# A change to a kernel

A Trainium2 kernel in Tile. Each change is traced through the code before it is run; then its result is given, and at the end why.

## The inputs

From the reference program:

~~~python
D_MODEL = 1024
BATCH = 1
SEQ = 256
DEPTH = 2
HEAD_DIM = 64
N_HEADS_A = 8
N_HEADS_B = 8
N_HEADS_C = 8
N_HEADS_D = 8
MOBA_BLOCK = 256
MOBA_TOPK = 3
MOBA_Q_CHUNK = 32
DILATED_BRANCHES = ((128, 1), (512, 4), (2048, 16))
Q_BLOCK = 128
MLA_Q_RANK = 256
MLA_KV_RANK = 256
MLA_NOPE_DIM = 64
MLA_ROPE_DIM = 32
MLA_V_DIM = 64
ROPE_THETA = 10000.0
REL_BUCKETS = 32
REL_MAX_DIST = 2048
D_FF = 2816
CONV_WIDTH = 3
NORM_EPS = 1e-6
N_EVEN = (DEPTH + 1) // 2
N_ODD = DEPTH // 2
AB_IN = 3 * HEAD_DIM * (N_HEADS_A + N_HEADS_B)
AB_OUT = HEAD_DIM * (N_HEADS_A + N_HEADS_B)
CD_IN = MLA_Q_RANK + MLA_KV_RANK + MLA_ROPE_DIM + 3 * HEAD_DIM * N_HEADS_D
CD_OUT = MLA_V_DIM * N_HEADS_C + HEAD_DIM * N_HEADS_D
N_META = 16
EPS = 1e-6
A_HEADS = 4
A_HEAD_DIM = 64
A_WIDTH = A_HEADS * A_HEAD_DIM
A_DECAY_RANK = 64
A_ICLR_RANK = 64
A_GATE_RANK = 128
A_GN_EPS = 64e-5
A_DECAY_SCALE = 0.6065306597126334
A_TOTAL = 3 * A_WIDTH + 2 * A_DECAY_RANK + 2 * A_ICLR_RANK + A_GATE_RANK
def setup_inputs(seed=0):
    out = dict(first_inputs(seed))
    for name, value in second_inputs(seed + 1).items():
        if name != "x":
            out[name + "_2"] = value
    return out
def setup_inputs(seed=0):
    import zlib
    import numpy as np
    out = dict(_drawn_inputs(seed))
    spreads = {}
    factors = {'mla_q_norm_g': 8.0,
     'ffn_conv_b': 2.738,
     'rw_gn_g_2': 5.429,
     'rw_gn_b_2': 5.88,
     'gl_norm_g_2': 5.336,
     'norm2_g_2': 3.317,
     'final_g_2': 2.76}
    for name, (base, spread) in spreads.items():
        noise = np.random.default_rng([zlib.crc32(name.encode()), seed]).standard_normal(out[name].shape)
        drawn = base * np.exp(spread * noise) if base else spread * noise
        out[name] = jnp.asarray(drawn.astype(out[name].dtype))
    for name, factor in factors.items():
        out[name] = (out[name] * factor).astype(out[name].dtype)
    return out
~~~

## The kernel

This version passes the check below. Parts that the changes do not touch are left out, as marked.

~~~python
import numpy as np
L, S, D, KD = 272, 256, 1024, 8
FF, FFE, NE, CAP = 2816, 1408, 16, 34
def _c(a):
    return np.ascontiguousarray(a)
def _cols(v):
    return np.asarray(v).reshape(-1, 128).T
def _slab(w):
    k, n = w.shape
    return w.reshape(k // 128, 128, n).transpose(1, 0, 2)
def _chunks(w, groups):
    return np.concatenate([_slab(w[:, g]).reshape(128, -1) for g in groups], axis=1)
# ... lines 13 to 38 left out
    return _c(np.concatenate(arrs, axis=1))
def constants():
# ... lines 41 to 64 left out
    oh = np.zeros((32, 384), f32)
    ok = (d >= 0) & (d < S)
    oh[_t5_bucket(np.maximum(d, 0)), np.arange(384)] = ok
    base_a = np.where(ok, 0.0, -1e30)
    mult = (d <= 128).astype(int) + ((d % 4 == 0) & (d <= 512)) + ((d % 16 == 0) & (d <= 2048))
# ... lines 70 to 89 left out
    for dd in range(2):
        f = (lambda a, b: a < b) if dd == 0 else (lambda a, b: a > b)
        g = (lambda a, b: a <= b) if dd == 0 else (lambda a, b: a >= b)
        parts = [g(pq, q64), f(pq, q64)]
# ... lines 94 to 103 left out
    for n in range(5):
        items.append((f"lv{n}", np.where(rev, lv[n, 1], lv[n, 0])))
    items.append(("id32", r32 == q[None]))
    t = np.arange(320)
    items.append(("gs", np.tile(np.concatenate([t % 64 != 0, t % 64 != 63]), (128, 1))))
    out["cst_2"] = _pack(C2, items)
    return out
# ... lines 111 to 117 stand in the diff
    A["xT"] = _c(_slab(_c(x.T)).reshape(128, -1))
    A["metaT"] = _c(_slab(_c(I["meta_2"].T)).reshape(128, -1))
    A["cT"] = _c(_cols(I["c"][0]))
    A["relT"] = _c(I["rel_bias"].T)
    v = []
    for l in range(2):
        v += [_cols(I["ada_b"][l]), _cols(I["mix_pre_g"][l]), _cols(I["mix_post_g"][l]), _cols(I["ffn_pre_g"][l]),
              _cols(I["ffn_post_g"][l])]
        v += [_cols(I["ffn_conv_w"][l][j]) for j in range(3)] + [_cols(I["ffn_conv_b"][l])]
    v += [_cols(I["mla_q_norm_g"][0]), _cols(I["mla_kv_norm_g"][0])]
    A["vec1"] = _c(np.concatenate(v, 1))
    v = []
    for l in range(2):
        g64 = np.asarray(I["gl_norm_g_2"][l])
        v += [_cols(I["norm1_g_2"][l]), _cols(I["rw_shift_2"][l][0]), _cols(I["rw_shift_2"][l][1])]
        v += [_cols(I["rw_w0_2"][l][d]) for d in range(2)] + [_cols(I["rw_a0_2"][l][d]) for d in range(2)]
        v += [_cols(I[n][l]) for n in ("rw_k_k_2", "rw_k_a_2", "rw_r_k_2", "rw_gn_g_2", "rw_gn_b_2", "df_subln_g_2")]
        v += [_cols(I["gl_gate_b_2"][l][d]) for d in range(2)] + [np.concatenate([g64, g64])[:, None]]
        v += [_cols(I["norm2_g_2"][l])]
    v += [_cols(I["final_g_2"])]
    A["vec2"] = _c(np.concatenate(v, 1))
    A["dlam"] = _c(np.broadcast_to(np.asarray(I["df_lam_2"]).reshape(1, 512), (128, 512)))
    sw = []
    for l in range(2):
        gate = np.zeros((128, 256), np.float32)
        for d in range(2):
# ... lines 144 to 150 stand in the diff
    w = lambda n: np.asarray(I[n])[0]
    A["ab_in"] = _c(w("ab_w_in").reshape(8, 128, 6, 512).transpose(2, 1, 0, 3).reshape(6, 128, 4096))
    A["ab_out"] = _c(w("ab_w_out").reshape(8, 128, 2, 512).transpose(2, 1, 0, 3).reshape(2, 128, 4096))
    A["cd_out"] = _c(w("cd_w_out").reshape(8, 128, 2, 512).transpose(2, 1, 0, 3).reshape(2, 128, 4096))
    ci = w("cd_w_in")
    main = np.concatenate([ci[:, :512], ci[:, 544:]], 1)
    A["cd_in"] = _c(main.reshape(8, 128, 4, 512).transpose(2, 1, 0, 3).reshape(4, 128, 4096))
    A["cd_kr"] = _c(_slab(np.concatenate([ci[:, 512:544], ci[:, 528:544], ci[:, 512:528]], 1)).reshape(128, 512))
    uq = w("mla_w_uq").reshape(256, 8, 96)
    uq = np.concatenate([uq, uq[:, :, 80:96], uq[:, :, 64:80]], 2).reshape(256, 1024)
    A["uqkv"] = _c(np.concatenate([_slab(uq).reshape(128, -1), _slab(w("mla_w_ukv")).reshape(128, -1)], 1))
    up = np.asarray(I["ffn_w_up"])
# ... lines 163 to 170 left out
    A["w_in2"] = _c(np.stack([_chunks(np.asarray(I["w_in_2"][l]), W2_GROUPS) for l in range(2)]))
    A["w_out2"] = _c(np.asarray(I["w_out_2"]).reshape(2, 8, 128, 2, 512)[:, MIX_ORDER].transpose(0, 3, 2, 1, 4)
                     .reshape(2, 2, 128, 4096))
    eg = [_r(0, 512), _r(512, 1024), _r(1024, 1408)]
    for n in ("1", "3"):
        e = np.asarray(I[f"e_w{n}_2"]).reshape(2, NE, 8, 128, FFE).transpose(0, 1, 3, 2, 4)
        o = np.empty((2, NE, 128, 8 * FFE), np.float32)
        off = 0
        for g in eg:
            m = 8 * len(g)
            o[..., off:off + m] = e[..., g].reshape(2, NE, 128, m)
            off += m
# ... lines 183 to 188 stand in the diff
WA = 3.0
WB = 2.0
TURNS = 1
DW = 1
SQ = 4
LAG = 4
LT = 1
# ... lines 196 to 219 left out
OP = mybir.AluOpType
AX = mybir.AxisListType
EPS = 1e-6
# ... lines 223 to 246 left out
        for _ in range(TURNS * len(self.q)):
# ... lines 248 to 259 left out
        if gen is not None and gen in self.q:
            self.q.remove(gen)
            self.q.appendleft(gen)
        while self.q and (gen is None or gen in self.q):
# ... lines 264 to 267 left out
class Kit:
    def __init__(self, ctx, tc, A, O):
        self.tc, self.nc, self.A, self.O, self.ctx = tc, tc.nc, A, O, ctx
# ... lines 271 to 274 left out
        self.ps = ctx.enter_context(tc.tile_pool(name="ps", bufs=8, space=bass.MemoryType.PSUM))
# ... lines 276 to 280 left out
        self.ident = self.cst("ident")
        self.ones = self.cst("ones")
# ... lines 283 to 287 left out
    def cst(self, name):
        o, n = CA[name]
        return self.ca[:, o:o + n]
    def bank(self, name="bank"):
        return self.ps.tile([128, 512], F32, name=name, tag="bank")
    def load(self, src, n=4096):
# ... lines 294 to 297 left out
        self.last = self.nc.sync.dma_start(out=t[:, :n], in_=src)
        return t
    def mm(self, out, lhsT, rhs, start=True, stop=True):
        self.nc.tensor.matmul(out, lhsT, rhs, start=start, stop=stop, skip_group_check=True)
    def mm3(self, out, a, b, start=True, stop=True):
        self.mm(out, a[0], b[0], start, False)
        self.mm(out, a[0], b[1], False, False)
        self.mm(out, a[1], b[0], False, stop)
# ... lines 306 to 313 left out
    def units(self, thunks, ahead=1):
        todo, ready = deque(thunks), deque()
        while todo or ready:
            while todo and len(ready) <= ahead:
                src = todo.popleft()()
                ready.append(self.split(src, src.shape[1]))
            yield ready.popleft()
    def cols(self, src, ms, nk=KD, width=512):
# ... lines 322 to 327 left out
    def rows(self, src):
        box = []
        def one(i):
            if not box:
                box.append(self.load(src))
            return box[0].rearrange("p (k n) -> p k n", k=KD)[:, 2 * i:2 * i + 2]
        return [lambda i=i: one(i) for i in range(4)]
    def tr(self, out, in_, n=None):
        k = in_.shape[0]
        self.nc.tensor.transpose(out, in_, self.ident[:k, :k] if n is None else n)
    def tr_mm(self, out, in_, n):
        self.mm(out, in_, n)
    def rstd(self, ps_cols, n, scale, eps=EPS):
        nc = self.nc
        v = self.tiny.tile([128, 24], F32, name="rv")
        nc.vector.tensor_scalar(v[:, :n], ps_cols, scale, eps, op0=OP.mult, op1=OP.add)
# ... lines 344 to 349 stand in the diff
    T0 = 16
    two = lambda t: (t[0], t[1])
    with ExitStack() as cx:
        K.hl = cx.enter_context(tc.tile_pool(name="hl1", bufs=HL1))
# ... lines 354 to 356 left out
        v1 = P1.tile([128, A["vec1"].shape[1]], F32, name="v1")
# ... lines 358 to 360 left out
        work = cx.enter_context(tc.tile_pool(name="wk1", bufs=1))
# ... lines 362 to 389 left out
        def need(l, third):
            g = ADA.get((l, third))
            if g is not None and (l, third) not in MOD:
                if g in fill.q:
                    fill.finish(g)
                else:
                    for _ in g:
                        pass
# ... lines 398 to 402 left out
            return t
        def gate_gain(l, g, s, name):
# ... lines 405 to 430 stand in the diff
                nc.vector.scalar_tensor_tensor(t, x[:, k, T0:], gs[:, k:k + 1], bc, op0=OP.mult, op1=OP.mult)
                nc.scalar.activation(hT[0][:, k], t, AF.Identity, bias=sh[:, k:k + 1])
# ... lines 433 to 440 left out
        def post_norm(st, z, last=False):
            fill(100.0)
            with tc.high_priority(offset=HP1):
                bc = scale_of(st)
                st = K.bank()
                for p in range(4):
                    zs = z[:, 2 * p:2 * p + 2]
                    nc.vector.tensor_tensor(zs, zs, bc[:, None, :].to_broadcast([128, 2, S]), op=OP.mult)
# ... lines 449 to 456 stand in the diff
        def fm(us, hT, emit, n=4, nk=KD):
            for i in range(0, n, 2):
                ps = K.bank()
                if i == 0:
                    w = [next(us), next(us)]
                    for k in range(nk):
                        for a in range(2):
                            K.mm3(ps[:, a * S:a * S + S], (w[a][0][:, k], w[a][1][:, k]), (hT[0][:, k], hT[1][:, k]),
                                  k == 0 and a == 0, k == nk - 1)
                    yield 0.654 * nk
# ... lines 467 to 519 left out
        def pv_heads(h, pr, v, heads, hh, o_ps):
            nk = h + 1
# ... lines 522 to 567 left out
        def even_mixer(hT, oT, cy, bias):
            P = cy.enter_context(tc.tile_pool(name="even", bufs=1))
# ... lines 570 to 601 left out
        def odd_mixer(hT, oT, cy, c1v):
            P = cy.enter_context(tc.tile_pool(name="odd", bufs=1))
# ... lines 604 to 626 left out
            def stick_b(h, G, zs, az):
                m, nk = G * 128, h + 1
# ... lines 629 to 637 left out
            def stick_c(h, js, hh, at, o_ps):
                nk, G = h + 1, len(js)
# ... lines 640 to 651 left out
            def mla_projs():
# ... lines 653 to 655 left out
                def wu(f):
                    if not wbox:
                        wbox.append(K.load(A["uqkv"]))
# ... lines 659 to 663 left out
                                      [:, :, 512 * g:512 * g + 512]) for g in range(2)]
                us = K.units(th)
# ... lines 666 to 675 stand in the diff
                        nc.vector.tensor_scalar(cr[:, c], pv[:, m], v1[:, og + c:og + c + 1], None, op0=OP.mult)
                yield from fm(us, hT, emit)
                w = next(us)
# ... lines 679 to 690 stand in the diff
                nc.vector.tensor_tensor(kf[64:96], t1[:, 0:1].to_broadcast([32, 8, S]),
                                        t1[:, 1:2].to_broadcast([32, 8, S]), op=OP.add)
                yield None
                bc = K.bank()
# ... lines 695 to 701 stand in the diff
                    nc.scalar.activation(cn[0][:, c], cr[:, c], AF.Copy)
                    nc.vector.tensor_tensor(cn[1][:, c], cr[:, c], cn[0][:, c].bitcast(F32), op=OP.subtract)
                yield None
                cq = [t[:, 0:2] for t in cn]
                for g in range(2):
                    w = next(us)
                    for i in range(2):
                        ps = K.bank()
                        for m in range(2):
                            c0 = 256 * i + 128 * m
                            for k in range(2):
                                K.mm3(ps[:, m * S:m * S + S], (w[0][:, k, c0:c0 + 128], w[1][:, k, c0:c0 + 128]),
                                      (cq[0][:, k], cq[1][:, k]), k == 0, k == 1)
                        pv = ps.rearrange("p (m t) -> p m t", m=2)
                        gs = slice(4 * g + 2 * i, 4 * g + 2 * i + 2)
# ... lines 717 to 725 left out
                for c0 in (0, 64):
                    src = ukv(wbox[0])[:, :, :, c0:c0 + 64]
# ... lines 728 to 759 left out
            def z_of(i):
                h, js = STEPS[i]
                G = len(js)
# ... lines 763 to 802 left out
        def conv_ffn(l, hT, gp, cy):
            P = cy.enter_context(tc.tile_pool(name="ffn", bufs=1))
# ... lines 805 to 807 left out
            NC_ = 22
# ... lines 809 to 838 left out
            gs = {}
# ... lines 840 to 883 left out
            last = [(next(us), gs.pop(c)) for c in range(NC_ - LT, NC_)]
# ... lines 885 to 891 left out
        def bias_table(BP, BG, BD):
# ... lines 893 to 900 left out
            gs = BG.tile([16, 384], F32, name="gs")
# ... lines 902 to 907 left out
            src = bass.AP(tensor=ap.tensor, offset=ap.offset, ap=[[1, 128], [384, 16], [1, 256]])
            return hk, src
        for l in range(2):
            with ExitStack() as cm:
# ... lines 912 to 914 left out
                with ExitStack() as cy:
                    MIXW[0] = cy.enter_context(tc.tile_pool(name="mixw", bufs=4))
                    K.widen(cy, f"wm{l}", (EXM0, 0)[l])
                    if l == 0:
                        BP = cy.enter_context(tc.tile_pool(name="bpre", bufs=1))
                        BD = cy.enter_context(tc.tile_pool(name="bdr", bufs=1, space=bass.MemoryType.DRAM))
                        with tc.tile_pool(name="bg", bufs=1) as BG:
# ... lines 922 to 924 left out
                    if l == 0:
                        nst = K.bank()
# ... lines 927 to 929 left out
                    with tc.high_priority(offset=HP1):
                        bc = scale_of(nst)
# ... lines 932 to 949 left out
                src = A["ab_out" if l == 0 else "cd_out"]
                us = K.units(K.cols(src[0], range(4)) + K.cols(src[1], range(4)))
                fill.add(ADA[l, 2])
                nst = out_proj(us, oT, gp, cm.enter_context(tc.tile_pool(name="zp", bufs=1)))
            tap(f"xm{l}", x)
            with ExitStack() as cy:
# ... lines 956 to 959 left out
                with tc.high_priority(offset=HP1):
                    bc = scale_of(nst)
# ... lines 962 to 964 left out
                pre_norm(hT, bc, gs_f, MOD[l, 1][:, 8:16])
                nst = conv_ffn(l, hT, gp_f, cy)
                if l == 0:
                    fill.add(ADA[1, 1])
            tap(f"xf{l}", x)
# ... lines 970 to 980 stand in the diff
    DEC = 0.6065306597126334
    with ExitStack() as c2x:
        P2 = c2x.enter_context(tc.tile_pool(name="p2", bufs=1))
        v2 = P2.tile([128, A["vec2"].shape[1]], F32, name="v2")
# ... lines 985 to 988 left out
        def derive(l, T):
# ... lines 990 to 1000 left out
            ls = T.tile([128, 2, 64], F32, name="lsc")
            for i in range(2):
                nc.vector.tensor_tensor_reduce(ls[:, i], dl[:, 128 * i:128 * i + 64], dl[:, 128 * i + 64:128 * i + 128],
# ... lines 1004 to 1011 left out
            return hw, oma, lam, sbl, sc_
# ... lines 1013 to 1020 stand in the diff
            b = K.bank()
            for t, r, n, c0 in TT3:
                K.tr(b[:, c0:c0 + n], col(t, r).to_broadcast([n, 128]), K.ident if t < 2 else K.ident[96:128, 96:128])
            return b[:, 0:L]
        def bcast_pair(pool, cols):
            w = pool.tile([128, 3, 2, 64], F32, name="bcw")
            nc.vector.tensor_copy(w, cols[:, :, :, None].to_broadcast([128, 3, 2, 64]))
            b = K.bank()
            for t, r, n, c0 in TT3:
                K.tr(b[:, c0:c0 + n], w[r, t].rearrange("p a b -> p (a b)"), K.ident if t < 2 else K.ident[96:128, 96:128])
            return b[:, 0:L]
        def proj(w, c0, n, uT, width):
            ps = K.bank()
            for k in range(KD):
# ... lines 1035 to 1041 stand in the diff
                nc.scalar.activation(dst[0][:, k], t, AF.Copy)
                (nc.gpsimd if k % 3 == 1 else nc.vector).tensor_tensor(dst[1][:, k], t, dst[0][:, k].bitcast(F32),
                                                                        op=OP.subtract)
        def proj3(w, n, uT):
            ps = K.bank()
            for k in range(KD):
                K.mm3(ps[:n, :L], (w[0][:, k], w[1][:, k]), (uT[0][:, k], uT[1][:, k]), k == 0, k == KD - 1)
            return ps
        def mixer(l, mixT, cm, nst):
            H = [slice(0, 64), slice(64, 128)]
            ch = lambda t: t.rearrange("p (c t) -> p c t", t=64)
            c5 = lambda t: t.rearrange("p (c n) -> p c n", c=5)
            M = cm.enter_context(tc.tile_pool(name="mx", bufs=1))
            c2 = M.tile([128, CONST["cst_2"].shape[1]], F32, name="c2")
            nc.sync.dma_start(out=c2, in_=A["cst_2"])
            sw = M.tile([128, 1024], F32, name="sw")
# ... lines 1058 to 1062 left out
            P = cm.enter_context(tc.tile_pool(name="mxp", bufs=1))
# ... lines 1064 to 1068 left out
            gate = P.tile([128, 2, L], F32, name="gate")
# ... lines 1070 to 1083 left out
            def project(R, U, DF, box):
                uT = [U.tile([128, KD, L], F32R, name=f"u{i}") for i in range(2)]
# ... lines 1086 to 1094 left out
                nts = R.tile([128, 3, L], F32, name="nts", tag="SK0")
# ... lines 1096 to 1184 left out
                for hp in range(2):
                    nc.vector.tensor_scalar(kk[:, hp, :L], kT[:, hp, :L], vec(l, "kk", 1, hp), None, op0=OP.mult)
                    sq = R.tile([128, L], F32, name="sqh", tag="og")
# ... lines 1188 to 1194 left out
                for hp in range(2):
                    bc = bcast_pair(R, kr_[:, :12].rearrange("p (t c) -> p t c", t=3)[:, :, 2 * hp:2 * hp + 2])
# ... lines 1197 to 1213 left out
            def directed(R, d, hp, rT, kT, kk, wd, ad, kds):
# ... lines 1215 to 1233 left out
                last = 63 if d == 0 else 0
# ... lines 1235 to 1261 left out
            def gla_decay(R, gq, gk, gad):
                f5 = five(R)
                la, ab = [f5[0], f5[2]], [f5[3], f5[4]]
# ... lines 1265 to 1276 left out
                for d in range(2):
# ... lines 1278 to 1285 left out
                    last = 63 if d == 0 else 0
# ... lines 1287 to 1303 left out
            def chains(R, hp, ob, W_):
# ... lines 1305 to 1329 left out
                T = tl("T", [10, 32], 2)
# ... lines 1331 to 1354 left out
                for lv in range(1, 5):
# ... lines 1356 to 1378 left out
                    T = Tn
# ... lines 1380 to 1382 left out
                ab = [(2, 3), (1, 0)]
# ... lines 1384 to 1472 left out
            def close(R, hp, ob):
# ... lines 1474 to 1487 left out
                bc = bcast_pair(R, r[:, :6].rearrange("p (t c) -> p t c", t=3))
# ... lines 1489 to 1492 left out
            def gla(G):
# ... lines 1494 to 1554 left out
                for hp in range(3):
                    if hp < 2:
# ... lines 1557 to 1568 left out
                        sq = G.tile([128, L], F32, name="gab", bufs=2)
                        nc.scalar.activation(sq, og[:, hp], AF.Square)
                    if hp > 0:
                        h = hp - 1
                        bc = bcast_pair(G, rs[h][:, :6].rearrange("p (t c) -> p t c", t=3))
# ... lines 1574 to 1582 left out
            def diff(E, box):
# ... lines 1584 to 1640 left out
                def sums(h):
                    st = K.bank()
                    sq = E.tile([128, L], F32, name="dsq")
                    nc.scalar.activation(sq, og[:, h], AF.Square)
                    for t, t0 in enumerate((0, 128, 144)):
                        K.mm(st[:, t:t + 1], sq[:, t0:t0 + 128], K.ones[:, 0:1])
                    return K.rstd(st[:, :3], 3, 1.0 / 128)
                def scaled(h, r):
                    bc = bcast_tok(lambda t, p: r[p, t:t + 1], 128)
# ... lines 1650 to 1652 left out
                work = items + ["end"]
# ... lines 1654 to 1683 left out
            with ExitStack() as cr:
                R = cr.enter_context(tc.tile_pool(name="rw", bufs=1))
# ... lines 1686 to 1689 left out
                with ExitStack() as cu:
# ... lines 1691 to 1693 left out
                    U = cu.enter_context(tc.tile_pool(name="mxu", bufs=1))
# ... lines 1695 to 1698 left out
                    fill.finish(box["others"])
                    K.hl = None
# ... lines 1701 to 1707 stand in the diff
                def w_out(c0, n, k0, nk):
                    def f():
                        if not slabs:
# ... lines 1711 to 1783 stand in the diff
                nc.vector.tensor_tensor(aff_s, lv, m[:, :, None].to_broadcast([128, 3, 16]), op=OP.subtract)
                nc.scalar.activation(aff_s, aff_s, AF.Exp)
                s = X.tile([128, 3], F32, name="rsum")
                nc.vector.tensor_reduce(s, aff_s, axis=AX.X, op=OP.add)
                nc.vector.reciprocal(s, s)
                nc.vector.tensor_tensor(aff_s, aff_s, s[:, :, None].to_broadcast([128, 3, 16]), op=OP.mult)
                pa = K.bank()
                K.tr(pa[0:16, 0:128], aff_s[:, 0])
# ... lines 1792 to 1806 stand in the diff
                    src = affT if rnd == 0 else wk
                    nc.vector.max(t8, src)
                    if rnd < 4:
# ... lines 1810 to 1815 stand in the diff
                nc.vector.tensor_tensor_scan(cq, one, gt, 0.0, op0=OP.mult, op1=OP.add)
                nc.vector.tensor_scalar(eq, affT, v34, None, op0=OP.is_equal)
# ... lines 1818 to 1860 stand in the diff
                    w1 = K.load(A["ew1"][l, e, :, off:off + 8 * n], 8 * n)
# ... lines 1862 to 1864 left out
                    for k in range(KD):
                        for i, w in enumerate((w1, w3)):
                            K.mm(pu[64 * i:64 * i + CAP, :n], xs[:, e // 4 % 2, k, CAP * (e % 4):CAP * (e % 4) + CAP], w[:, k * n:(k + 1) * n], start=k == 0,
                                 stop=k == KD - 1)
                    hb = hid[turn[0] % 3]
                    turn[0] += 1
                    nc.scalar.activation(hb[0:CAP, :n], pu[0:CAP, :n], AF.Copy)
                    nc.vector.tensor_copy(hb[64:64 + CAP, :n], pu[64:64 + CAP, :n])
                    pt = K.bank()
                    nf = n // 128
                    for f in range(nf):
                        K.tr(pt[:, 128 * f:128 * f + 128], hb[:, 128 * f:128 * f + 128])
                    pv = pt[:, :n].rearrange("p (f c) -> p f c", f=nf)
# ... lines 1878 to 1883 stand in the diff
                    for f in range(n):
                        for i in range(2):
                            K.mm(py[64 * i:64 * i + CAP, :], hT[:, f0 + f], w[:, f * 1024 + 512 * i:f * 1024 + 512 * i + 512],
                                 start=f0 + f == 0, stop=f0 + f == 10)
                ys = Y.tile([128, 512], F32, name="ys")
                nc.scalar.activation(ys[0:CAP], py[0:CAP], AF.Copy)
                nc.vector.tensor_copy(ys[64:64 + CAP], py[64:64 + CAP])
                for k in range(KD):
                    i = k // 4
                    r = slice(64 * i, 64 * i + CAP)
                    pc = K.bank()
# ... lines 1895 to 1903 stand in the diff
                one_expert(e)
            return nst
# ... lines 1906 to 1918 stand in the diff
                K.widen(ce, f"wx2{l}", EXTRA2)
                K.turn = 0
                tap(f"hm{l}", x)
                st = experts(l, ce, mixT, swr, st)
            tap(f"he{l}", x)
# ... lines 1924 to 1930 stand in the diff
                if k % 4 == 3:
# ... lines 1932 to 1935 left out
        K = Kit(ctx, tc, A, O)
        quiet = lambda name, t: None
        second_block(K, quiet, first_block(K, quiet))
def kernel(**inputs):
    import concourse.bacc as bacc
    from concourse.bass_utils import run_bass_kernel_spmd
    nc = bacc.Bacc("TRN2", target_bir_lowering=False, num_devices=1)
    arrays = {f"in_{k}": v for k, v in prep({k: np.asarray(v) for k, v in inputs.items()}).items()}
    A = {k[3:]: nc.dram_tensor(k, v.shape, F32, kind="ExternalInput").ap() for k, v in arrays.items()}
# ... lines 1945 to 1950 left out
~~~

## The check

Each version is built for the chip and then run in the instruction-level simulator with its race detector on. The run must end, and the outputs must be finite and agree with the reference within bounds. A version can fail by a data race, a semaphore race, a deadlock, NaN or inf, wrong values, a read of memory that it has not written, or a refusal by the build. The simulator fills memory that was never written with NaN and refuses most reads of bytes that still belong to an earlier tile. Tile gives a tile its slot at its first write; tiles of one tag take their slots in the order in which the code first writes them, while other ready work may be reordered; a deadlock over slots is found when the kernel is built. The race detector takes semaphore waits and drains, with what follows from them, as order. Queue order serves between TensorE's matmuls and transposes, except in the row-tile case below; on another engine it does not order a compute instruction's write after an earlier compute instruction's read, whatever the distance. It also counts as data races, when nothing orders them, two engines on one PSUM bank and 32-partition quadrant, reads included; two matmuls from different row tiles of one tiling mode into one bank and quadrant; and two Pool instructions in which different Q7 cores both read or both write the same 16 partitions, the cores being counted from each operand's start partition. A wait on an engine's compute instruction covers its earlier compute instructions. Most reads of SBUF or PSUM bytes last written under another tensor's name are refused, padding included.

## Change 1, to the kernel above

~~~diff
--- before.py
+++ after.py
@@ -111,7 +111,7 @@
 CONST = constants()
 V1 = dict(ada=0, mpre=48, mpost=56, fpre=64, fpost=72, cw=80, cb=212, n=256)
 V2 = dict(n1=0, sh=8, w0=26, a0=30, kk=34, ka=36, rk=38, gng=40, gnb=42, sub=44, gb=45, gn=47, n2=48, n=56)
-SW = dict(wup=0, aup=256, gup=512, gate=768, router=1024, n=1152)
+SW = dict(wup=0, aup=256, gup=512, gate=768, router=1024, sel=1168, n=1184)
 def prep(I):
     A = dict(CONST)
     x = np.asarray(I["x"])[0]
@@ -144,7 +144,8 @@
             gate[16 * d:16 * d + 16, 128 * d:128 * d + 128] = I["gl_gate_up_2"][l][d]
         sw.append(np.concatenate([np.asarray(I["rw_w_up_2"][l]).reshape(128, 256),
                                   np.asarray(I["rw_a_up_2"][l]).reshape(128, 256), I["rw_g_up_2"][l], gate,
-                                  _slab(np.asarray(I["router_2"][l])).reshape(128, -1)], 1))
+                                  _slab(np.asarray(I["router_2"][l])).reshape(128, -1), np.zeros((128, 16), np.float32),
+                                  np.tile(np.eye(32, 16, dtype=np.float32), (4, 1))], 1))
     A["sw"] = _c(np.stack(sw))
     A["ada"] = _c(np.asarray(I["ada_w"]).reshape(2, 4, 2, 128, 3, 2048).transpose(0, 4, 1, 3, 2, 5)
                   .reshape(2, 3, 4, 128, 4096))
@@ -183,6 +184,7 @@
         A[f"ew{n}"] = o
     A["ew2"] = _c(np.asarray(I["e_w2_2"]).reshape(2, NE, 11, 128, D).transpose(0, 1, 3, 2, 4))
     return A
+OX = 2
 FD = 3.0
 FG = 0.1
 FB = 0.1
@@ -344,6 +346,15 @@
         r = self.tiny.tile([128, 24], F32, name="rr")
         nc.gpsimd.tensor_tensor(r[:, :n], v[:, :n], self.cst("half")[:, :n], op=OP.pow)
         return r
+    def add_squares(self, st, k, sq):
+        j = 32 * (k % 4)
+        self.mm(st[j:j + 32, :sq.shape[1]], self.ones[:, 0:32], sq, start=k < 4, stop=k >= 4)
+    def token_sums(self, st, tiles, g4):
+        self.nc.scalar.activation(g4, st[:, :g4.shape[1]], AF.Copy)
+        out = self.bank()
+        for t, t0 in enumerate(tiles):
+            self.mm(out[:, t:t + 1], g4[:, t0:t0 + 128], self.ones[:, 0:1], start=t == 0)
+        return out
 def first_block(K, tap):
     tc, nc, A, fill = K.tc, K.nc, K.A, K.fill
     x = K.x
@@ -405,26 +416,25 @@
             t = P1.tile([128, KD], F32, name=name)
             nc.vector.tensor_tensor(t, s, vec(l, g, 8), op=OP.mult)
             return t
-        def sums(st, sq, first, last):
-            for h in range(2):
-                K.mm(st[:, h:h + 1], sq[:, 128 * h:128 * h + 128], K.ones[:, 0:1], start=first and h == 0, stop=last)
         def spread(r):
             bc = K.bank()
             for h in range(2):
                 K.tr(bc[:, 128 * h:128 * h + 128], r[:, h:h + 1].to_broadcast([128, 128]), K.ident)
             return bc[:, 0:S]
+        def squares():
+            return work.tile([128, 2, S], F32, name="sq2", bufs=SQ)
         def pair_sums(st, p, src, dve=False):
-            sq = work.tile([128, 2, S], F32, name="sq2", bufs=SQ)
+            sq = squares()
             if dve:
                 nc.vector.tensor_tensor(sq, src, src, op=OP.mult)
             else:
                 nc.scalar.activation(sq, src, AF.Square)
             for i in range(2):
-                sums(st, sq[:, i], p == i == 0, p == 3 and i == 1)
+                K.add_squares(st, 2 * p + i, sq[:, i])
         def x_pair(p):
             return x[:, 2 * p:2 * p + 2, T0:]
         def scale_of(st):
-            return spread(K.rstd(st[:, 0:2], 2, 1.0 / D))
+            return spread(K.rstd(K.token_sums(st, (0, 128), squares()[:, 0])[:, 0:2], 2, 1.0 / (32 * D)))
         def pre_norm(hT, bc, gs, sh):
             for k in range(KD):
                 t = work.tile([128, S], F32, name="h0", bufs=3)
@@ -449,8 +459,8 @@
                     (nc.vector if p % 2 == 1 else nc.gpsimd).tensor_tensor(x_pair(p), x_pair(p), zs, op=OP.add)
                     if last:
                         for k in (2 * p, 2 * p + 1):
-                            sq = work.tile([128, 2, S], F32, name="sq2", bufs=SQ).rearrange("p a b -> p (a b)")[:, :L]
-                            square_sums(K, sq, st, k, k == 0, k == KD - 1)
+                            sq = squares().rearrange("p a b -> p (a b)")[:, :L]
+                            square_sums(K, sq, st, k)
                     else:
                         pair_sums(st, p, x_pair(p))
             return st
@@ -666,10 +676,9 @@
                 og = 2 * V1["n"]
                 cr = WO.tile([128, 4, S], F32, name="cr")
                 sq = []
-                st = K.bank("mst")
                 def emit(i, ps):
                     pv = ps.rearrange("p (m t) -> p m t", m=2)
-                    sq.append(work.tile([128, 2, S], F32, name="sq2", bufs=SQ))
+                    sq.append(squares())
                     nc.scalar.activation(sq[i], pv, AF.Square)
                     for m in range(2):
                         c = 2 * i + m
@@ -679,12 +688,15 @@
                 kp = K.bank()
                 for k in range(KD):
                     K.mm3(kp[:64, :S], (w[0][:, k], w[1][:, k]), (hT[0][:, k], hT[1][:, k]), k == 0, k == 7)
+                p4, st = K.bank(), K.bank()
                 for c in range(4):
-                    for h in range(2):
-                        K.mm(st[:, 2 * (c // 2) + h:2 * (c // 2) + h + 1], sq[c // 2][:, c % 2, 128 * h:128 * h + 128],
-                             K.ones[:, 0:1], start=c == 0 and h == 0, stop=c % 2 == 1)
+                    K.mm(p4[32 * c:32 * c + 32, :S], K.ones[:, 0:32], sq[c // 2][:, c % 2])
+                g4 = squares()[:, 0]
+                nc.scalar.activation(g4, p4[:, :S], AF.Copy)
+                for h in range(2):
+                    K.mm(st[:, 2 * h:2 * h + 2], g4[:, 128 * h:128 * h + 128], K.cst("hb"), start=h == 0)
                 yield 4.0
-                r = K.rstd(st[:, 0:4], 4, 1.0 / 256)
+                r = K.rstd(st[:, 0:4], 4, 1.0 / (32 * 256))
                 t1 = WO.tile([32, 2, S], F32, name="kr1", bufs=1)
                 nc.vector.tensor_tensor(t1[:, 0], kp[0:32, :S], rope[0:32], op=OP.mult)
                 nc.vector.tensor_tensor(t1[:, 1], kp[32:64, :S], rope[32:64], op=OP.mult)
@@ -695,7 +707,7 @@
                 for part in range(2):
                     for h in range(2):
                         c = 2 * part + h
-                        K.tr(bc[:, 128 * c:128 * c + 128], r[:, c:c + 1].to_broadcast([128, 128]), K.ident)
+                        K.tr(bc[:, 128 * c:128 * c + 128], r[:, 2 * h + part:2 * h + part + 1].to_broadcast([128, 128]), K.ident)
                 for c in range(4):
                     b = bc[:, S * (c // 2):S * (c // 2) + S]
                     nc.vector.tensor_tensor(cr[:, c], cr[:, c], b, op=OP.mult)
@@ -970,11 +982,9 @@
         fill.finish()
         K.hl = None
         return nst
-def square_sums(K, sq, st, k, first, last):
-    nc = K.nc
-    nc.scalar.activation(sq, K.x[:, k], AF.Square)
-    for t, t0 in enumerate((0, 128, 144)):
-        K.mm(st[:, t:t + 1], sq[:, t0:t0 + 128], K.ones[:, 0:1], start=first and t == 0, stop=last)
+def square_sums(K, sq, st, k):
+    K.nc.scalar.activation(sq, K.x[:, k], AF.Square)
+    K.add_squares(st, k, sq)
 def second_block(K, tap, st=None):
     tc, nc, A, fill = K.tc, K.nc, K.A, K.fill
     x = K.x
@@ -1013,8 +1023,8 @@
         lam_init = lambda l: 0.8 - 0.6 * math.exp(-0.3 * l)
         with tc.tile_pool(name="p2d", bufs=1) as T2:
             derived = [derive(l, T2) for l in range(2)]
-        def token_scale(st):
-            r = K.rstd(st[:, 0:3], 3, 1.0 / D)
+        def token_scale(st, g4):
+            r = K.rstd(K.token_sums(st, (0, 128, 144), g4)[:, 0:3], 3, 1.0 / (32 * D))
             return bcast_tok(lambda t, p: r[p, t:t + 1], 128)
         TT3 = ((0, slice(0, 128), 128, 0), (1, slice(0, 128), 128, 128), (2, slice(96, 128), 32, 240))
         def bcast_tok(col, width):
@@ -1035,7 +1045,7 @@
                 K.mm(ps[:n, :L], w[:, k * width + c0:k * width + c0 + n], uT[:, k], start=k == 0, stop=k == KD - 1)
             return ps
         def norm_split(nts, gcols, dst, st):
-            bc = token_scale(st)
+            bc = token_scale(st, nts[:, 0])
             for k in range(KD):
                 t = nts[:, k % 3]
                 nc.vector.scalar_tensor_tensor(t, x[:, k], gcols[:, k:k + 1], bc, op0=OP.mult, op1=OP.mult)
@@ -1701,7 +1711,9 @@
                 E = cr.enter_context(tc.tile_pool(name="fi", bufs=1))
                 K.hl = cr.enter_context(tc.tile_pool(name="hl3", bufs=2))
                 mh, ml = (E.tile([128, 7, L], F32R, name=n) for n in ("mh", "ml"))
-                def halves(k, i):
+                SLOT = [1, 0, 1, 2, 3, 4, 5, 6]
+                def halves(k):
+                    i = SLOT[k]
                     nc.scalar.activation(mh[:, i], mixT[:, k], AF.Copy)
                     nc.vector.tensor_tensor(ml[:, i], mixT[:, k], mh[:, i].bitcast(F32), op=OP.subtract)
                 slabs = []
@@ -1711,73 +1723,72 @@
                             slabs.extend(K.load(A["w_out2"][l, h]) for h in range(2))
                         return slabs[c0 // 512].rearrange("p (k n) -> p k n", k=KD)[:, k0:k0 + nk, c0 % 512:c0 % 512 + n]
                     return f
-                us = K.units([w_out(256 * i, 256, k0, nk) for k0, nk in ((0, 4), (4, 3)) for i in range(4)]
-                             + [w_out(512 * h, 512, 7, 1) for h in range(2)])
-                def add_out(ks):
-                    for i in range(4):
+                us = K.units([w_out(256 * i, 256, 0, 4) for i in range(4)] + [w_out(256 * i, 256, 4, 3) for i in range(OX)]
+                             + [w_out(256 * i, 256, 7, 1) for i in range(OX)]
+                             + [w_out(256 * i, 256, 4, 4) for i in range(OX, 4)])
+                def add_out(ks, parts, st=None):
+                    for i in parts:
                         w = next(us)
                         for m in (2 * i, 2 * i + 1):
                             ps = K.bank()
                             c = slice(128 * (m % 2), 128 * (m % 2) + 128)
                             for n, k in enumerate(ks):
-                                K.mm3(ps[:, :L], (w[0][:, n, c], w[1][:, n, c]), (mh[:, k - 1], ml[:, k - 1]), n == 0,
+                                s_ = SLOT[k]
+                                K.mm3(ps[:, :L], (w[0][:, n, c], w[1][:, n, c]), (mh[:, s_], ml[:, s_]), n == 0,
                                       n == len(ks) - 1)
                             nc.vector.tensor_tensor(x[:, m], x[:, m], ps[:, :L], op=OP.add)
+                            if st is not None:
+                                square_sums(K, E.tile([128, L], F32, name="gab", bufs=2), st, m)
                             yield 0.35 * len(ks)
                 def out_first():
                     yield from box["diff"]
                     for k in (2, 3, 4, 5):
-                        halves(k, k - 1)
+                        halves(k)
                     yield 0.0
-                    yield from add_out((2, 3, 4, 5))
+                    yield from add_out((2, 3, 4, 5), range(4))
                     yield from gg
                     for k in (6, 7, 1):
-                        halves(k, k - 1)
+                        halves(k)
                     yield 0.0
-                    yield from add_out((6, 7, 1))
+                    yield from add_out((6, 7, 1), range(OX))
                 gg = fill.add(gla(E))
                 fill.add(out_first())
                 ob1 = K.bank("yacc")
                 weave([chains(R, 0, ob1, WB), close(R, 1, ob0)])
                 weave([close(R, 0, ob1)])
                 fill.finish()
-                halves(0, 0)
+                halves(0)
                 st = K.bank()
-                for h in range(2):
-                    w = next(us)
-                    for m in range(4 * h, 4 * h + 4):
-                        ps = K.bank()
-                        c = slice(128 * (m % 4), 128 * (m % 4) + 128)
-                        K.mm3(ps[:, :L], (w[0][:, 0, c], w[1][:, 0, c]), (mh[:, 0], ml[:, 0]))
-                        nc.vector.tensor_tensor(x[:, m], x[:, m], ps[:, :L], op=OP.add)
-                        square_sums(K, E.tile([128, L], F32, name="gab", bufs=2), st, m, m == 0, m == 7)
+                for _ in add_out((0,), range(OX), st):
+                    pass
+                for _ in add_out((6, 7, 1, 0), range(OX, 4), st):
+                    pass
                 K.hl = None
             return st
         def experts(l, ce, uT, swr, st):
             E = ce.enter_context(tc.tile_pool(name="ex", bufs=1))
             hid = [E.tile([128, 512], F32, name=f"hid{i}") for i in range(3)]
-            for t in hid:
-                nc.vector.memset(t, 0.0)
             utok = E.tile([128, 2, D], F32, name="utok")
-            utl = E.tile([16, D], F32, name="utl")
+            utl = E.tile([128, 256], F32, name="utl")
             aff_s = E.tile([128, 3, 16], F32, name="aff")
             affT = E.tile([16, L], F32, name="affT")
             slT = E.tile([16, L], F32, name="slT")
             oh = E.tile([128, 3, NE, CAP], F32, name="oh")
             with ExitStack() as ct:
                 X = ct.enter_context(tc.tile_pool(name="exr", bufs=1))
-                bc = token_scale(st)
+                bc = token_scale(st, X.tile([128, L], F32, name="g4"))
                 lt = K.bank()
                 for k in range(KD):
                     nc.vector.scalar_tensor_tensor(uT[:, k], x[:, k], vec(l, "n2", 8)[:, k:k + 1], bc, op0=OP.mult,
                                                    op1=OP.mult)
-                    K.mm(lt[0:16, :L], swr[:, 16 * k:16 * k + 16], uT[:, k], start=k == 0, stop=k == KD - 1)
+                    j = 32 * (k % 4)
+                    K.mm(lt[j:j + 32, :L], swr[:, 16 * k:16 * k + 32], uT[:, k], start=k < 4, stop=k >= 4)
                 tap(f"u2{l}", uT)
-                ls = X.tile([16, L], F32, name="rls")
-                nc.scalar.activation(ls, lt[0:16, :L], AF.Copy)
+                ls = X.tile([128, L], F32, name="rls")
+                nc.scalar.activation(ls, lt[:, :L], AF.Copy)
                 lg = K.bank()
                 for t, t0 in enumerate((0, 128, 144)):
-                    K.tr(lg[:, 16 * t:16 * t + 16], ls[:, t0:t0 + 128])
+                    K.mm(lg[:, 16 * t:16 * t + 16], ls[:, t0:t0 + 128], swr[:, 144:160], start=t == 0)
                 lv = lg[:, 0:48].rearrange("p (t e) -> p t e", t=3)
                 m = X.tile([128, 3], F32, name="rm")
                 nc.vector.tensor_reduce(m, lv, axis=AX.X, op=OP.max)
@@ -1792,15 +1803,18 @@
                 K.tr(pa[0:16, 128:256], aff_s[:, 1])
                 K.tr(pa[0:16, 240:272], aff_s[96:128, 2], K.ident[96:128, 96:128])
                 nc.scalar.activation(affT, pa[0:16, :L], AF.Copy)
+                pl = K.bank()
                 for q in range(2):
-                    pus = [K.bank() for _ in range(3)]
+                    pus = [K.bank() for _ in range(2)]
                     for k in range(4):
-                        kk_ = 4 * q + k
-                        for t, n in ((0, 128), (1, 128), (2, 16)):
-                            K.tr(pus[t][:n, 128 * k:128 * k + 128], uT[:, kk_, 128 * t:128 * t + n])
-                    nc.scalar.activation(utok[:, 0, 512 * q:512 * q + 512], pus[0], AF.Copy)
-                    nc.scalar.activation(utok[:, 1, 512 * q:512 * q + 512], pus[1], AF.Copy)
-                    nc.scalar.activation(utl[:, 512 * q:512 * q + 512], pus[2][0:16], AF.Copy)
+                        for t in range(2):
+                            K.tr(pus[t][:, 128 * k:128 * k + 128], uT[:, 4 * q + k, 128 * t:128 * t + 128])
+                    for t in range(2):
+                        nc.scalar.activation(utok[:, t, 512 * q:512 * q + 512], pus[t], AF.Copy)
+                for k in range(KD):
+                    j = 32 * (k % 4)
+                    K.tr_mm(pl[j:j + 32, 128 * (k // 4):128 * (k // 4) + 128], uT[:, k, 240:272], K.ident)
+                nc.scalar.activation(utl, pl[:, 0:256], AF.Copy)
                 wk = X.tile([16, L], F32, name="wk")
                 t8 = X.tile([16, 8], F32, name="t8")
                 for rnd in range(5):
@@ -1810,6 +1824,10 @@
                         nc.vector.match_replace(wk, t8, src, -1.0)
                 v34 = t8[:, 1:2]
                 gt, eq, cq = (X.tile([16, L], F32, name=n) for n in ("rgt", "req", "rcq"))
+                slz = X.tile([16, 4, 2, 16], F32, name="slz")
+                nc.gpsimd.memset(slz, 0.0)
+                for t in hid:
+                    nc.gpsimd.memset(t, 0.0)
                 one = X.tile([16, L], F32, name="rone")
                 nc.gpsimd.memset(one, 1.0)
                 nc.vector.tensor_scalar(gt, affT, v34, None, op0=OP.is_gt)
@@ -1818,43 +1836,43 @@
                 nc.vector.tensor_tensor_scan(slT, one, eq, cq[:, L - 1:L], op0=OP.mult, op1=OP.add)
                 nc.vector.tensor_tensor(slT, slT, eq, op=OP.mult)
                 nc.vector.copy_predicated(slT, gt.bitcast(I32), cq)
+                nc.gpsimd.tensor_copy(slz[:, :, 1], slT[:, None, 256:272].to_broadcast([16, 4, 16]))
                 ps = K.bank()
                 K.tr(ps[:, 0:16], slT[:, 0:128])
                 K.tr(ps[:, 16:32], slT[:, 128:256])
-                K.tr(ps[0:16, 32:48], slT[:, 256:272])
+                K.tr(ps[:, 32:48], slz.rearrange("p a b n -> p (a b n)"))
                 io = K.cst("iota")
                 sl_ = X.tile([128, 3, 16], F32, name="st")
-                nc.vector.tensor_copy(sl_[:, 0:2], ps[:, 0:32].rearrange("p (t e) -> p t e", t=2))
-                nc.vector.tensor_copy(sl_[0:16, 2], ps[0:16, 32:48])
+                nc.vector.tensor_copy(sl_, ps[:, 0:48].rearrange("p (t e) -> p t e", t=3))
                 for g in range(4):
                     gs = slice(4 * g, 4 * g + 4)
-                    for t, n in ((0, 128), (1, 128), (2, 16)):
-                        nc.vector.tensor_tensor(oh[:n, t, gs], io[:n, None, :].to_broadcast([n, 4, CAP]),
-                                                sl_[:n, t, gs, None].to_broadcast([n, 4, CAP]), op=OP.is_equal)
+                    for t in range(3):
+                        nc.vector.tensor_tensor(oh[:, t, gs], io[:, None, :].to_broadcast([128, 4, CAP]),
+                                                sl_[:, t, gs, None].to_broadcast([128, 4, CAP]), op=OP.is_equal)
             Y = ce.enter_context(tc.tile_pool(name="exw", bufs=2))
             xs = uT.rearrange("p k n -> p (k n)").rearrange("p (g k n) -> p g k n", g=2, k=KD)
             widths = (512, 512, 384)
             def gather(g):
-                for k0, n in ((0, 3), (3, 3), (6, 2)):
-                    pg = K.bank()
-                    for k in range(n):
-                        o = pg[:, 136 * k:136 * k + 136]
-                        for t, m in ((0, 128), (1, 128), (2, 16)):
-                            src = utok[:, t] if t < 2 else utl
-                            K.mm(o, src[:, 128 * (k0 + k):128 * (k0 + k) + 128],
-                                 oh[:m, t, 4 * g:4 * g + 4].rearrange("p e c -> p (e c)"), start=t == 0, stop=t == 2)
-                    nc.scalar.activation(xs[:, g % 2, k0:k0 + n], pg[:, :136 * n].rearrange("p (k n) -> p k n", k=n), AF.Copy)
+                hot = [oh[:, t, 4 * g:4 * g + 4].rearrange("p e c -> p (e c)") for t in range(3)]
+                for k0 in (0, 2):
+                    pg = [K.bank() for _ in range(2)]
+                    for i in range(2):
+                        for q in range(2):
+                            k = k0 + i + 4 * q
+                            for t in range(2):
+                                K.mm(pg[i][:, 136 * q:136 * q + 136], utok[:, t, 128 * k:128 * k + 128], hot[t],
+                                     start=t == q == 0, stop=False)
+                    for q in range(2):
+                        for i in range(2):
+                            j = 32 * (k0 + i)
+                            K.mm(pg[i][:, 136 * q:136 * q + 136], utl[j:j + 32, 128 * q:128 * q + 128], hot[2][j:j + 32],
+                                 start=False)
+                    for i in range(2):
+                        nc.scalar.activation(xs[:, g % 2, k0 + i::4], pg[i][:, :272].rearrange("p (q n) -> p q n", q=2),
+                                             AF.Copy)
             turn = [0]
             nst = K.bank("nst")
             def one_expert(e):
-                sp = K.bank()
-                K.mm(sp[:, :L], K.ident[0:16, e:e + 1].to_broadcast([16, 128]), slT)
-                ap = K.bank()
-                K.mm(ap[:, :L], K.ident[0:16, e:e + 1].to_broadcast([16, 128]), affT)
-                ab = Y.tile([128, L], F32, name="ab")
-                nc.scalar.activation(ab, ap[:, :L], AF.Copy)
-                pe = Y.tile([128, L], F32, name="pe")
-                nc.vector.scalar_tensor_tensor(pe, sp[:, :L], K.cst("iotap"), ab, op0=OP.is_equal, op1=OP.mult)
                 hT = Y.tile([128, 11, CAP], F32, name="hT")
                 off = 0
                 for j, n in enumerate(widths):
@@ -1878,6 +1896,14 @@
                     sl = Y.tile([128, 4, CAP], F32, name="sl")
                     nc.scalar.activation(sl[:, :nf], pv[:, :, 0:CAP], AF.Silu)
                     nc.vector.tensor_tensor(hT[:, 4 * j:4 * j + nf], sl[:, :nf], pv[:, :, 64:64 + CAP], op=OP.mult)
+                sp = K.bank()
+                K.mm(sp[:, :L], K.ident[0:16, e:e + 1].to_broadcast([16, 128]), slT)
+                ap = K.bank()
+                K.mm(ap[:, :L], K.ident[0:16, e:e + 1].to_broadcast([16, 128]), affT)
+                ab = Y.tile([128, L], F32, name="ab")
+                nc.scalar.activation(ab, ap[:, :L], AF.Copy)
+                pe = Y.tile([128, L], F32, name="pe")
+                nc.vector.scalar_tensor_tensor(pe, sp[:, :L], K.cst("iotap"), ab, op0=OP.is_equal, op1=OP.mult)
                 py = K.bank()
                 for f0, n in ((0, 4), (4, 4), (8, 3)):
                     w = K.load(A["ew2"][l, e, :, f0:f0 + n].rearrange("p f n -> p (f n)"), n * 1024)
@@ -1895,9 +1921,9 @@
                     K.mm(pc[:, :L], ys[r, 128 * (k % 4):128 * (k % 4) + 128], pe[r])
                     nc.vector.tensor_tensor(x[:, k], x[:, k], pc[:, :L], op=OP.add)
                     if e == NE - 1 and k > 0:
-                        square_sums(K, Y.tile([128, L], F32, name="nsq"), nst, k - 1, k == 1, False)
+                        square_sums(K, Y.tile([128, L], F32, name="nsq"), nst, k - 1)
                 if e == NE - 1:
-                    square_sums(K, Y.tile([128, L], F32, name="nsq"), nst, KD - 1, False, True)
+                    square_sums(K, Y.tile([128, L], F32, name="nsq"), nst, KD - 1)
             for e in range(NE):
                 if e % 4 == 0:
                     gather(e // 4)
@@ -1906,13 +1932,13 @@
         if st is None:
             st = K.bank()
             for k in range(KD):
-                square_sums(K, P2.tile([128, L], F32, name="nsq"), st, k, k == 0, k == KD - 1)
+                square_sums(K, P2.tile([128, L], F32, name="nsq"), st, k)
         for l in range(2):
             with ExitStack() as ce:
                 MT = ce.enter_context(tc.tile_pool(name="mt", bufs=1))
                 mixT = MT.tile([128, KD, L], F32, name="mixT")
-                swr = MT.tile([128, 128], F32, name="swr")
-                nc.sync.dma_start(out=swr, in_=A["sw"][l, :, 1024:1152])
+                swr = MT.tile([128, 160], F32, name="swr")
+                nc.sync.dma_start(out=swr, in_=A["sw"][l, :, SW["router"]:])
                 with ExitStack() as cq:
                     st = mixer(l, mixT, cq, st)
                 tap(f"mix{l}", mixT)
@@ -1924,7 +1950,7 @@
         with ExitStack() as cf:
             F = cf.enter_context(tc.tile_pool(name="fin", bufs=1))
             o = F.tile([128, KD, S], F32, name="o")
-            bc = token_scale(st)
+            bc = token_scale(st, F.tile([128, L], F32, name="g4"))
             for k in range(KD):
                 nc.vector.scalar_tensor_tensor(o[:, k], x[:, k, 16:], v2[:, 2 * V2["n"] + k:2 * V2["n"] + k + 1],
                                                bc[:, 16:], op0=OP.mult, op1=OP.mult)
~~~

### Trace

1. Hunks in order.
- `SW`, `prep`: the small-weight slab grows from 1152 to 1184 columns (16 zeros, then a 16-column selector).
- `OX = 2`.
- `Kit`: new `add_squares` (32-partition slices of a bank) and `token_sums` (bank to SBUF `g4` to a new bank).
- First block: `sums` removed; `squares()` gives tag `sq2`, 4 slots; `scale_of` uses `token_sums`.
- MLA: `p4`, `st`, `g4`, constant `hb`, new column order in `r`.
- `square_sums` loses two arguments; `token_scale` gains `g4`.
- Mixer tail: `SLOT`, new unit order, `add_out(ks, parts, st)`.
- Experts: `hid` memset moved to Pool; `utl`, `lt`, `ls`, `lg`, `pl`, `slz`, `oh`, `gather` reshaped; `sp`/`ap`/`pe` moved later.
- `swr` is 160 wide; the final norm gets a `g4`.

2. `add_squares`: `self.mm(st[j:j+32, ...], self.ones[:, 0:32], sq, start=k < 4, stop=k >= 4)`. k=0 writes partitions 0-31, k=3 writes 96-127, k=4 returns to 0-31, k=7 to 96-127. Does a start at k=1 erase k=0's written-bits? The Trainium skill's PSUM page gives the zero region on trn2 as the bank times the quadrants written, so k=1 clears only 32-63. k=4 finds quadrant 0's bits set and adds. All four matmuls contract 128 rows, so they are column tiles of one row tile, and the bank rule on row tiles is not touched. Output starts 0/32/64/96 are legal. The width of `ones` is set in a left-out line; the code slices `[:, 0:1]` out of it, which fits a wider constant.

3. `token_sums`: ScalarE copies `st[:, :W]` to `g4`, then `g4[:, t0:t0+128]` is contracted with `ones[:, 0:1]`. Is any partition of `st` unwritten? After k=0..3 every quadrant has W columns, W=256 or 272, equal to `g4.shape[1]`. Each token's sum appears 32 times, and the scale is `1.0 / (32 * D)`, so the mean is right. In `out`, start falls only on t=0; t=1,2 find clear bits and overwrite. Closed by the scale.

4. Callers. `pair_sums` passes k=2p+i, so p=0,1 start and p=2,3 add; the callers in left-out lines formerly needed p=0 first and p=3 last, and a 0..3 order suits the new rule. `post_norm(last)` flattens a 512-column `sq2` tile to 272 and sends k=2p, 2p+1. `g4` takes a fifth `sq2` turn after four squares: its slot frees when earlier matmuls finish, and these do not depend on `g4`. No cycle.

5. MLA. c=0..3 writes `p4[32*c:32*c+32, :S]`, each with start in its own quadrant; ScalarE then reads all 128 partitions, all written. `sq[0]`, `sq[1]` and `g4` hold three of four slots. `hb` is a constant whose definition is left out; with two columns marking halves of the partitions, column 0 sums c=0,1 (q) and column 1 sums c=2,3 (kv). `st[:, 2*h:2*h+2]` is thus (half h, part), so the reader must use 2h+part: `r[:, 2 * h + part:2 * h + part + 1]`. It does. The scale `1/(32*256)` matches two chunks of 128 repeated 32 times. h=1 has no start, but h=0 cleared the bank's bits.

6. `norm_split` gives `nts[:, 0]`, later rewritten as `t` for k=0. Could that rewrite overtake the `token_sums` matmuls? It uses `bc`, which descends from those matmuls through `rstd`; Tile also records the read-then-write. Closed.

7. Mixer units. The list is four (0,4), two (4,3), two (7,1), two (4,4). Consumption: `add_out((2,3,4,5), range(4))` takes 4; `add_out((6,7,1), range(OX))` takes 2; after `fill.finish()`, `(0,)` over parts 0,1 takes 2; `(6,7,1,0)` over parts 2,3 takes 2. Ten of ten, with matching weight positions: 4..7 are k=6,7,1,0, as the old list had (4,3) for 6,7,1 and 7 for k=0. `c` in a 256-wide unit is 0:128 or 128:256; m=4..7 comes from parts 2,3. Both slabs were already needed to the end before.

8. `SLOT = [1, 0, 1, 2, 3, 4, 5, 6]`: k=0 lands on k=2's slot. Is k=2 still wanted? Its only readers are the first `add_out`, all traced before `halves(0)`; the last call uses slots 5,6,0,1, holding k=6,7,1,0. The yields before `halves(1)` are unchanged, so its place relative to `close(R, 1, ob0)` is as it was. Squares come for m=0..3 only after k=0 is added to those rows, and m=4..7 after their last group. `st` starts on m<4 and adds on m≥4. Closed.

9. Router. `lt[j:j+32]` uses `swr[:, 16k:16k+32]`; k=7 reads 112:144, the last router block and the zeros. For k<7 partitions 16-31 of a quadrant collect the next block's products: finite and unwanted. `swr[:, 144:160]` is sheet columns 1168:1184, `eye(32,16)` tiled four times, so rows 16-31 are zero and the four quadrants add up per expert. The DMA slice 1024:1184 is 160 wide, equal to the tile. Correct logits.

10. Tail tokens. `tr_mm(pl[j:j+32, 128*(k//4) ...], uT[:, k, 240:272], K.ident)` puts tokens 240..271 of chunk k in quadrant k%4, column half k//4. k=4's start clears bits of k=0's columns but not data, and nothing accumulates there. `utl` copies a fully written [128,256].
`slz` as [16,128] has zeros at 32a..32a+15 and slots of tokens 256..271 at 32a+16..32a+31. The Pool memset precedes the Pool copy; both start at partition 0, so one core serves them, and the overlap is tracked by Tile. Transposed, all 128 partitions of `ps[:, 32:48]` are written, so the wider copy to `sl_` reads no stale bytes. Are tokens 240..255 counted twice? Their slot is 0, as for an unselected token in the other two tiles, so they add no row.

11. `gather`. `start=t == q == 0` is true only for t=0, q=0; q=1 overwrites clear bits, t=1 adds. The 32-row matmuls: k0=0 gives `pg[0]` row tile 0 and `pg[1]` row tile 32; k0=2 gives fresh banks with 64 and 96. Do two row tiles of one mode meet in one bank? Both q for a given i share j, so each bank sees one 32-row tile. The full-array matmuls before them are another mode. Operands `utl[j:j+32]` and `hot[2][j:j+32]` share a start. Chunk k0+i+4q sits in quadrant k0+i, half q: matched. `xs[:, g % 2, k0 + i::4]` has two entries, shape [128,2,136], equal to the input; four pairs cover k=0..7. Bank reuse passes through the ScalarE copy.

12. `hid`: Pool zeros all three before any expert, then rows 0-33 and 64-97 are rewritten; transposes read the rest as zero. `sp`/`ap` move past the hidden loop but before `pe[r]` is used; at most a few banks are live.

13. Space: `utl` drops 3 KiB per partition; `g4` and `slz` add about 1.6 KiB; `swr` adds 128 bytes through the mixer, whose total cannot be formed.

14. Weighing. The riskiest new access is the 32-row matmul into a bank already open; `j = 32 * (k0 + i)` with one bank per i closes it. What stays open are only left-out facts: the widths of `ones` and `hb`, and mixer space. No fault was found; the forecast is a pass.

Verdict before the run: it passes the check (chance of passing: 87 in 100).

### Result

The version passed the check.

## Why change 1 passed

A near version failed with a data race:

~~~text
PsumBankConflict: PSUM bank conflict (core 0): PE WRITE(bank_11718) and the earlier PE WRITE(bank_11718) both use PSUM bank 0, partitions 0-31, and nothing orders them: the earlier instruction is PE instruction #7394 and engine PE is only synchronized with PE instructions through #7387. PSUM collision: two Tensor Engine matmuls from different row tiles (stationary operands at SBUF partitions 0 and 32, tiling mode 32x128) write the same PSUM bank quadrant (partitions 0-127 and 0-127) without ordering. The PE array runs different row tiles of one tiling mode concurrently; on trn2 this is NRT error 1004 (PSUM_COLLISION) at 4 or more fp32 columns per matmul and silently wrong sums at 1-2 columns [cut]
~~~

From that version to this one (the hunks that bear on the fault; one other is left out):

~~~diff
--- before.py
+++ after.py
@@ -1854,15 +1854,21 @@
             widths = (512, 512, 384)
             def gather(g):
-                for k0, n in ((0, 3), (3, 3), (6, 2)):
-                    pg = K.bank()
-                    hot = [oh[:, t, 4 * g:4 * g + 4].rearrange("p e c -> p (e c)") for t in range(3)]
-                    for k in range(n):
-                        for t in range(2):
-                            K.mm(pg[:, 136 * k:136 * k + 136], utok[:, t, 128 * (k0 + k):128 * (k0 + k) + 128], hot[t],
-                                 start=t == 0, stop=False)
-                    for k in range(n):
-                        j, o = 32 * ((k0 + k) % 4), 128 * ((k0 + k) // 4)
-                        K.mm(pg[:, 136 * k:136 * k + 136], utl[j:j + 32, o:o + 128], hot[2][j:j + 32], start=False)
-                    nc.scalar.activation(xs[:, g % 2, k0:k0 + n], pg[:, :136 * n].rearrange("p (k n) -> p k n", k=n), AF.Copy)
+                hot = [oh[:, t, 4 * g:4 * g + 4].rearrange("p e c -> p (e c)") for t in range(3)]
+                for k0 in (0, 2):
+                    pg = [K.bank() for _ in range(2)]
+                    for i in range(2):
+                        for q in range(2):
+                            k = k0 + i + 4 * q
+                            for t in range(2):
+                                K.mm(pg[i][:, 136 * q:136 * q + 136], utok[:, t, 128 * k:128 * k + 128], hot[t],
+                                     start=t == q == 0, stop=False)
+                    for q in range(2):
+                        for i in range(2):
+                            j = 32 * (k0 + i)
+                            K.mm(pg[i][:, 136 * q:136 * q + 136], utl[j:j + 32, 128 * q:128 * q + 128], hot[2][j:j + 32],
+                                 start=False)
+                    for i in range(2):
+                        nc.scalar.activation(xs[:, g % 2, k0 + i::4], pg[i][:, :272].rearrange("p (q n) -> p q n", q=2),
+                                             AF.Copy)
             turn = [0]
             nst = K.bank("nst")
~~~

The place most likely to break is `gather`'s tail contraction, where a 32-row stationary slice is added into an open PSUM bank. The passing version computes `j = 32 * (k0 + i)` and writes `pg[i]`, so both q matmuls of one bank use the same row tile: 0 and 32 for k0=0, then 64 and 96 for k0=2, each in its own bank.

The near version kept one `pg` per group of up to three chunks and took `j` from `32 * ((k0 + k) % 4)`. Group (0, 3) therefore put row tiles 0, 32 and 64 into one bank, at different 136-column slices. The message reports exactly such a pair: "stationary operands at SBUF partitions 0 and 32, tiling mode 32x128", one bank, nothing ordering them. It identifies only #7394, so the source pair is likely: chunks 0 and 1, or 4 and 5 in group (3, 3), give those partitions.

The deciding rule stands in the message and in the Trainium skill's PSUM page: different row tiles of one tiling mode must not access one bank and quadrant at once, and the chip does not arbitrate. Disjoint columns do not help. The one other hunk between the two versions is not printed; the diff's heading counts it as not bearing on the fault. No chip run is shown.

The trace in hindsight. Step 11 decided it: it asked whether two row tiles of one mode meet in one bank and closed that with one bank per i.

Step 2 is wrong on a count: "All four matmuls contract 128 rows"; `add_squares` is called for k=0..7, eight matmuls over four quadrants. Each still contracts 128 rows, so its finding stands.

The result settles, for the check, the doubts left on the widths of `ones` and `hb` and on mixer space, all in left-out lines. Step 10's remark that slot 0 adds no row also rested on the left-out `iota`.

To carry over. When a contraction is cut into 32-row slices, list the stationary start partition of every matmul by PSUM bank and check that different row tiles of one tiling mode never write one bank and quadrant unordered, even at disjoint columns.
